# A change to a kernel

A Trainium2 kernel in raw Bass. Each change is traced through the code before it is run; then its result is given, and at the end why.

## The inputs

From the reference program:

~~~python
D_MODEL = 1024
BATCH = 1
SEQ = 256
DEPTH = 1
CONV_DIM = 1024
CONV_WIDTH = 3
DIFF_HEADS = 8
DIFF_HEAD_DIM = 64
DIFF_V_DIM = 2 * DIFF_HEAD_DIM
Q_BLOCK = 128
N_BUCKETS = 32
MAX_DISTANCE = 128
MEM_LEN = 256
CROSS_HEADS = 4
CROSS_HEAD_DIM = D_MODEL // CROSS_HEADS
PEER_HEADS = 8
N_KEYS = 128
N_EXPERTS = N_KEYS * N_KEYS
PEER_TOPK = 16
PEER_DK = 256
PEER_DK_HALF = PEER_DK // 2
PEER_CHUNK = 128
IN_SPLITS = [CONV_DIM, CONV_DIM, CONV_DIM,
             DIFF_HEADS * 2 * DIFF_HEAD_DIM,
             DIFF_HEADS * 2 * DIFF_HEAD_DIM,
             DIFF_HEADS * DIFF_V_DIM,
             D_MODEL, D_MODEL]
IN_COLS = sum(IN_SPLITS)
DEPTH_2 = 2
N_A = DEPTH_2 // 2
N_B = DEPTH_2 - N_A
HEAD_DIM = 64
MIX_WIDTH = D_MODEL
MEM_HEADS = 4
MEM_WIDTH = MEM_HEADS * HEAD_DIM
MAIN_WIDTH = MIX_WIDTH - MEM_WIDTH
POOL_WINDOWS = (2, 4, 8, 16)
POOL_GROUPS = len(POOL_WINDOWS)
POOL_GROUP_DIM = MAIN_WIDTH // POOL_GROUPS
SWA_Q_HEADS = MAIN_WIDTH // HEAD_DIM
WINDOW = 128
def setup_inputs(seed=0):
    out = dict(first_inputs(seed))
    for name, value in second_inputs(seed + 1).items():
        if name != "x":
            out[name + "_2"] = value
    return out
def setup_inputs(seed=0):
    import zlib
    import numpy as np
    out = dict(_drawn_inputs(seed))
    spreads = {}
    factors = {'lambda_q1': 5.273,
     'lambda_k2': 8.0,
     'subln_g': 6.29,
     'norm_cross_g': 8.0,
     'norm_mem_g': 8.0,
     'norm_ffn_g': 8.0,
     'w_pq': 3.941,
     'sub_keys': 3.964,
     'peer_u': 4.354,
     'peer_v': 3.938,
     'norm_mix_2': 4.254,
     'pool_scale_2': 4.228,
     'kv_norm_2': 8.0,
     'k_norm_2': 8.0,
     'q_norm_2': 23.104,
     'mem_norm_2': 8.0,
     'mem_q_norm_2': 8.0,
     'mem_k_norm_2': 8.0,
     'sinks_2': 64.0,
     'norm_mlp_2': 5.459}
    for name, (base, spread) in spreads.items():
        noise = np.random.default_rng([zlib.crc32(name.encode()), seed]).standard_normal(out[name].shape)
        drawn = base * np.exp(spread * noise) if base else spread * noise
        out[name] = __import__('jax').numpy.asarray(drawn.astype(out[name].dtype))
    for name, factor in factors.items():
        out[name] = (out[name] * factor).astype(out[name].dtype)
    return out
~~~

## The kernel

This version passes the check below. Parts that the changes do not touch are left out, as marked.

~~~python
import math
from contextlib import ExitStack
import numpy as np
import concourse.bass as bass
from concourse import mybir
F32 = mybir.dt.float32
F32R = mybir.dt.float32r
I32 = mybir.dt.int32
U32 = mybir.dt.uint32
ALU = mybir.AluOpType
ACT = mybir.ActivationFunctionType
AX = mybir.AxisListType
P = 128
D = 1024
S = 256
KC = D // P
TB = S // P
CW = 512
HEADS = 8
HD = 64
# ... lines 21 to 26 left out
PAIRS = PH * TOPK
# ... lines 28 to 30 left out
POOL_WINDOWS = (2, 4, 8, 16)
# ... lines 32 to 53 left out
CHUNKS = (["q", "q", "k", "k", "v", "v", "cx", "cx", "cc", "cc", "cb", "cb", "gc", "gc", "ga", "ga"]
          + ["ck", "ck", "cv", "cv", "cout", "cout", "aout", "aout", "mixo", "mixo"]
          + ["cq", "cq", "co", "co", "pq", "pq", "pq", "pq"]
          + ["mkva", "mkvb", "ina", "ina", "outa", "outa"] + ["upa"] * 8 + ["downa"] * 8
          + ["kvb", "inb", "inb", "outb", "outb"] + ["upb"] * 8 + ["downb"] * 8)
NCHUNK = len(CHUNKS)
NHALF = 2 * NCHUNK
WIDE = ("v", "cv", "mixo", "co", "outa", "outb", "downa", "downb")
MEMORY = ("mkva", "mkvb")
PAIRED = ("q", "k", "cx", "ck", "cq", "upa", "upb")
# ... lines 64 to 69 stand in the diff
SPARE = 2 * CHUNKS.index("pq") % RAW
def ring():
    first, later = 2 * CHUNKS.index("pq"), 2 * CHUNKS.index("ina")
    slot, turn, before = [], [], []
# ... lines 74 to 86 left out
ROOT_LATER = ("cross", "ffn", "mlpa", "mixb", "mlpb")
ROOTED = [n for n in FIRST_CHUNK if n not in ROOT_LATER]
# ... lines 89 to 94 left out
def plan():
    lin, last, misc, early = {}, {}, {}, {}
    lin_uses, misc_uses = [0] * 4, [0] * 4
    def place(where, uses, key, bank=None):
        bank = len(where) % 4 if bank is None else bank
        where[key] = 4 * uses[bank] + bank
        uses[bank] += 1
# ... lines 102 to 136 left out
    def m(*name):
        place(misc, misc_uses, name, len(misc) % 2 if name[0] == "sc" else None)
# ... lines 139 to 145 left out
        for key in between:
# ... lines 147 to 173 left out
    for h in range(PH):
        m("sc", h)
    for l in "ab":
        for j in range(4):
# ... lines 178 to 184 stand in the diff
    norm("mlpa")
    norm("mixb")
    m("kr")
    for j in range(2):
# ... lines 189 to 192 left out
    return lin, last, misc, early
def build(nc, x_in, mem_in, mem2_in, wstream, experts, vecs_in, bc_in, final_g, rel_in, keys_in, pool_in,
          consts_in, onehot_in, cnt_in, scratch, out):
    LIN, LAST, MISC, EARLY = plan()
    ctx = ExitStack()
    with ctx:
# ... lines 199 to 201 left out
        def sem(name):
            sems[name] = ctx.enter_context(nc.semaphore(name))
            return sems[name]
# ... lines 205 to 210 left out
        op_hi, op_lo = op[:, 0], op[:, 1]
# ... lines 212 to 218 left out
        ident = consts[:, 0:P]
        mean128 = consts[:, P:2 * P]
        mean64 = consts[:, 2 * P:3 * P]
        iota16 = consts[:, 3 * P:3 * P + TOPK]
        def part(at, *shape):
            n = int(np.prod(shape))
            v = arena[:, at:at + n]
            if len(shape) == 2:
                v = v.rearrange("p (a b) -> p a b", a=shape[0])
            if len(shape) == 3:
                v = v.rearrange("p (a b c) -> p a b c", a=shape[0], b=shape[1])
            if len(shape) == 4:
                v = v.rearrange("p (a b c d) -> p a b c d", a=shape[0], b=shape[1], c=shape[2])
            return v
        prob = part(18432, 4, TB, S)
        prob_t = part(20480, 2, 2 * S)
        root_diag = part(18432, TB, P)
# ... lines 236 to 243 left out
        bias = part(14336, HEADS, S)
# ... lines 245 to 252 left out
        junk = part(16384, KC, S)
# ... lines 254 to 256 left out
        keys = raw[:, SPARE, :, :].rearrange("p a (b k) -> p (a b) k", b=2)
        rows = part(0, GSLOTS, 2 * D)
        score = part(16384, TB, 2 * PH, NKEYS)
        staged = [part(at, 2, S) for at in 2 * [19456, 19968] + 2 * [16384, 16896]]
# ... lines 261 to 266 stand in the diff
        raw2 = part(13568, KC, S)
        q_swa = part(0, 2, KC, S)
        k_swa = part(4096, 2, S)
        sqk = part(13568, 4, S)
# ... lines 271 to 273 left out
        query_root = part(17664, 4, 8)
# ... lines 275 to 278 left out
        gfin = part(16384, D)
        x_gained = part(17408, D)
# ... lines 281 to 312 left out
        small = sb("small", [P, 16])
# ... lines 314 to 319 left out
        norm_hi = sem("norm_hi")
        norm_lo = sem("norm_lo")
# ... lines 322 to 325 left out
        half_done = sem("half_done")
        first_block_done = sem("first_block_done")
        lin_free = [sem(f"lin_free{i}") for i in range(4)]
        misc_full = sem("misc_full")
        misc_free = [sem(f"misc_free{i}") for i in range(4)]
# ... lines 331 to 341 left out
        scores_ready = sem("scores_ready")
        gfin_in = sem("gfin_in")
        pool_in_s = sem("pool_in_s")
        alibi_in = sem("alibi_in")
# ... lines 346 to 351 stand in the diff
        v_zeros = sem("v_zeros")
        query_gains = sem("query_gains")
        out_s = sem("out_s")
        dve_chain = sem("dve_chain")
# ... lines 356 to 361 left out
        root_ready = sem("root_ready")
# ... lines 363 to 389 left out
        acc_used = sem("acc_used")
# ... lines 391 to 398 left out
        def lin_bank(key):
            return banks[LIN[key] % 4]
        def misc_bank(key):
            return banks[4 + MISC[key] % 4]
        def wait_lin(eng, key):
            if key in EARLY:
                eng.wait_ge(first_block_done, EARLY[key])
            else:
                eng.wait_ge(half_done, LAST[key])
        def wait_misc(eng, key):
            eng.wait_ge(misc_full, MISC_ORDER[key] + 1)
        def empty_lin(ins, key):
            ins.then_inc(lin_free[LIN[key] % 4], 1)
        def empty_misc(ins, key):
            ins.then_inc(misc_free[MISC[key] % 4], 1)
        def lin_emptied(eng, key):
            eng.wait_ge(lin_free[LIN[key] % 4], LIN[key] // 4 + 1)
        def misc_emptied(eng, key):
            eng.wait_ge(misc_free[MISC[key] % 4], MISC[key] // 4 + 1)
        def gain(name):
            a, n = VEC[name]
            return vecs[:, a:a + n]
        NORMS = ["mix", "mem", "mem2", "cross", "ffn", "final", "mixa", "mlpa", "mixb", "mlpb"]
        def stats(n):
            st = stat[:, NORMS.index(n) % 2, :]
            return st[:, 0:4].rearrange("p (t j) -> p t j", t=TB), st[:, 8:10], st[:, 10:12], st[:, 12:14]
# ... lines 425 to 431 left out
        def norm_pairs(n, k=0):
            return 4 * OPERANDS.index((n, k))
# ... lines 434 to 437 left out
        n_units = n_items = 0
        for kind, items, group in (("diff", HEADS, 2), ("cross", CROSS_HEADS, 1), ("mema", MEM_HEADS, 1),
                                   ("swa", SWA_HEADS, 1), ("memb", MEM_HEADS, 1)):
# ... lines 441 to 447 stand in the diff
            ins.then_inc(ready, 1)
        def point(eng, name):
            eng.wait_ge(ready, POINTS.index(name) + 1)
# ... lines 451 to 460 left out
        def _(sp):
            def load(n):
# ... lines 463 to 469 left out
                sp.dma_start(r, wstream[STREAM[n]].rearrange("p (a b) -> p a b", a=KC)).then_inc(landed, 16)
# ... lines 471 to 495 left out
        def _(pool):
            pool.memset(small[:, 14:16], -0.5).then_inc(pool_chain, 1)
            pool.wait_ge(pool_chain, 1)
            def rstd(n, tb=None):
# ... lines 500 to 503 left out
                pool.tensor_tensor(rs[:, c], ms[:, c], small[:, 14:16][:, c], ALU.pow).then_inc(rstd_s, 1)
# ... lines 505 to 528 left out
            for t in (3, 4):
# ... lines 530 to 532 left out
                for level in range(last + 1):
                    dst, src, back = sums[level + 1], sums[level], POOL_WINDOWS[level] // 2
                    pool.tensor_copy(dst[:, t, 0:back], src[:, t, 0:back])
                    step(pool.tensor_tensor(dst[:, t, back:S], src[:, t, back:S], src[:, t, 0:S - back], ALU.add))
                for lo, hi, group in window_parts(t):
                    ins = pool.tensor_tensor(w0[lo:hi, t, :], sums[group + 1][lo:hi, t, :], cnt[lo:hi, t, :], ALU.mult)
# ... lines 539 to 556 left out
        def _(act):
# ... lines 558 to 563 left out
            def high_parts(upto):
                for n in range(halves[0], min(upto, NHALF)):
                    act.wait_ge(raw_in[SLOT[n]], 16 * (TURN[n] + 1))
                    if n >= HI:
                        act.wait_ge(half_done, n - HI + 1)
                    act.activation(w_hi[:, n % HI, :, :], raw[:, SLOT[n], :, :], ACT.Copy).then_inc(hi_ready, 1)
                halves[0] = max(halves[0], upto)
            def product(key):
                high_parts(LAST[key] + 2)
                wait_lin(act, key)
# ... lines 574 to 580 left out
            def high_rows(n, gain_, buf, k=0, tiles=range(4)):
                for j in tiles:
# ... lines 583 to 585 left out
                    for f in range(2):
                        t = 2 * j + f
                        e = act.activation(op_hi[:, buf, t, :], misc_bank(("xT", n, j))[:, f * S:(f + 1) * S], ACT.Copy,
                                           scale=gain(gain_)[:, t:t + 1])
                    e.then_inc(norm_hi, 1)
            def squares_and_rows(n, weight, buf, gain_=None):
                def square(c, tb):
                    lin_emptied(act, (weight, 2 * c + tb))
                    act.activation(junk[:, 4 * tb + 2 * c:4 * tb + 2 * c + 2, :],
                                   x[:, tb, c * CW:(c + 1) * CW].rearrange("p (a b) -> p a b", a=2), ACT.Square,
                                   accum_out=stats(n)[0][:, tb, c:c + 1]).then_inc(squares, 1)
# ... lines 597 to 607 left out
            def exps(kind, u):
# ... lines 609 to 618 left out
                for qb in range(TB):
                    n = seen_keys(kind, qb)
                    scale = {}
                    if kind == "cross":
                        scale = dict(scale=roots_of("cross")[:, qb:qb + 1])
                    if kind in ("mema", "swa", "memb"):
                        scale = dict(scale=query_inv.rearrange("p a b -> p (a b)")[:, query_at(kind, u, qb)])
                    e = act.activation(prob[:, r, qb, 0:n], src[:, qb, 0:n], ACT.Exp, **scale,
                                       bias=nmax[:, r, qb:qb + 1], accum_out=ssum[:, r, qb:qb + 1])
# ... lines 628 to 644 left out
            def attention(kind, items, group, lag, fill=(), between=None, after=None, begun=False):
# ... lines 646 to 651 left out
                for i in range(items):
# ... lines 653 to 660 left out
                    elif after:
                        free_prob(kind, i + lag, group)
                        exps(after, i + lag - items)
                    if i < len(fill) and fill[i]:
# ... lines 665 to 675 stand in the diff
                e = act.activation(dst, src, ACT.Copy, scale=scale) if scale is not None \
                    else act.activation(dst, src, ACT.Copy)
                empty_lin(e, key)
            sum_squares("mix", x, lambda tb: act.wait_ge(x_in_s[tb], 16))
            high_parts(1)
            act.wait_ge(vecs_in_s, 16)
            high_rows("mix", "mix", 0)
            point(act, "zeros")
            for j in range(4):
# ... lines 685 to 688 left out
                chain(act, act.activation(q_half[0:HD, 0, 2 * j:2 * j + 2, :], src[0:HD], ACT.Copy,
                                          scale=HD ** -0.5), act_chain)
                act.activation(q_half[HD:P, 1, 2 * j:2 * j + 2, :], src[HD:P], ACT.Copy, scale=HD ** -0.5)\
                   .then_inc(queries_ready, 1)
            act.wait_ge(squares, squares_of("mix"))
# ... lines 694 to 722 left out
            act.activation(small[:, 2:4], small[:, 0:2], ACT.Exp).then_inc(lam_exps, 1)
# ... lines 724 to 733 left out
            def gate_sigmoid(name, dst):
                for j in range(4):
                    lin_emptied(act, (name, j))
                act.activation(dst[:, :, :], dst[:, :, :], ACT.Sigmoid).then_inc(gates_ready, 1)
# ... lines 738 to 743 left out
            act.activation(sub_mean, means, ACT.Identity, bias=small[0:HEADS, 8:9]).then_inc(sub_means, 1)
# ... lines 745 to 776 left out
            act.sem_inc(gelu_ready, 1)
# ... lines 778 to 797 left out
            def weigh_rows(k):
                s = k % GSLOTS
                act.wait_ge(dot_ready, k + 2)
                act.activation(gact[:, s:s + 2], dots[:, s:s + 2], ACT.Gelu,
                               scale=stats("ffn")[3][:, k // PAIRS:k // PAIRS + 1]).then_inc(gelu_ready, 1)
                act.wait_ge(gelu_ready, k // 2 + 2)
                act.wait_ge(row_free, k + 2)
                for e in range(2):
                    at = k % PAIRS + e
                    act.activation(wact[:, s + e:s + e + 1], gact[:, s + e:s + e + 1], ACT.Copy,
                                   scale=weight[:, k // PAIRS, at:at + 1]).then_inc(wact_ready, 1)
                act.wait_ge(wact_ready, k + 2)
                for e in range(2):
                    act.activation(diag[:, s + e, :], ident, ACT.Copy, scale=wact[:, s + e:s + e + 1])\
                       .then_inc(diag_ready, 1)
            def square_block(n, tb, src, dst):
                act.activation(dst, src, ACT.Square, accum_out=stats(n)[1][:, tb:tb + 1]).then_inc(squares, 1)
            def high_block(tb, j):
                for f in range(2):
# ... lines 817 to 823 stand in the diff
                wait_misc(act, key)
                if l == 1 and j == 0:
                    act.wait_ge(hf_ready, 2)
                for f in range(2):
                    t = 2 * j + f
                    e = act.activation(mem_hi[l][:, t, :], misc_bank(key)[:, f * S:(f + 1) * S], ACT.Copy,
                                       scale=gain("mem2" + "ab"[l])[:, t:t + 1])
                e.then_inc(norm_hi, 1)
# ... lines 832 to 839 left out
            def root_memory(l):
                key = ("mkr", "ab"[l])
                wait_misc(act, key)
                empty_misc(act.activation(mem_root[:, 2 * l:2 * l + 2, :],
                                          misc_bank(key).rearrange("p (a b) -> p a b", a=2), ACT.Sqrt,
                                          bias=small[:, 9:10]), key)
            def memory_work(k):
# ... lines 847 to 863 left out
                if k == 148:
                    act.wait_ge(norm_lo, norm_pairs("mem2", 1) + 4)
# ... lines 866 to 876 left out
            for n in range(TB * PH):
                for j in range(0, TOPK, 2):
# ... lines 879 to 882 left out
                    if n == TB * PH - 1 and j == 10:
                        act.wait_ge(early_turned, 1)
                        for i in range(4):
                            e = high_block(0, i)
                        e.then_inc(early_hi, 1)
                if n == PH - 1:
                    act.dma_start(gfin, bass.AP(final_g.tensor, 0, [[0, P], [1, D]])).then_inc(gfin_in, 16)
                if n == PH:
                    act.wait_ge(acc_used, 2)
                    square_block("final", 0, x[:, 0, :], x_gained)
# ... lines 893 to 908 stand in the diff
                                          bias=small[:, 9:10]), key)
            def mlp(l):
                wt = "up" + l
                for j in range(16):
                    high_parts(LAST[(wt, 2 * j)] + HI)
                    h = hidden[:, 2 * j:2 * j + 2, :]
                    lin_emptied(act, (wt, 2 * j))
                    lin_emptied(act, (wt, 2 * j + 1))
                    chain(act, act.activation(h, h, ACT.Relu), act_chain)
                    act.activation(h, h, ACT.Square).then_inc(hidden_ready, 1)
            def pool_high(g, j):
                t = 3 * g + j
                wait_misc(act, ("pool", g, j))
                act.activation(op_hi[:, 1, t, :], misc_bank(("pool", g, j))[:, 0:S], ACT.Copy,
                               scale=gain("pool")[:, t:t + 1]).then_inc(pool_hi, 1)
# ... lines 924 to 931 left out
            def query_roots(key, j):
                wait_misc(act, key)
                if key[0] == "qr":
                    by_token(key, j, ACT.Sqrt)
                    return
                empty_misc(act.activation(query_root[:, j, :], misc_bank(key)[:, 0:8], ACT.Sqrt,
                                          bias=small[:, 9:10]), key)
            def by_token(key, j, f):
                act.wait_ge(eps_ready, 1)
                for tb in range(TB):
                    c = slice(4 * tb, 4 * tb + 4)
                    e = act.activation(query_root[:, j, c], misc_bank(key)[:, c], f, bias=small[:, tb:tb + 1])
                empty_misc(e, key)
# ... lines 945 to 956 stand in the diff
            pool_high(0, 1)
            exps("mema", 3)
            high_parts(LAST[("ina", 3)] + 1)
# ... lines 960 to 963 left out
            high_parts(LAST[("ina", 3)] + 2)
# ... lines 965 to 978 left out
            for tb in range(TB):
                for c in range(2):
                    e = act.activation(v_swa[:, tb, :, c, c * HD:(c + 1) * HD], v[:, tb, :, c, :], ACT.Copy,
                                       scale=roots_of("mixb")[:, tb:tb + 1])
            empty_lin(e, ("kvb", 1))
            lin_emptied(act, ("kvb", 0))
            act.activation(sqk[:, 0:2, :], k_swa[:, :, :], ACT.Square).then_inc(head_sq, 1)
# ... lines 986 to 1010 left out
        def _(pe):
            state = {"half": 0, "misc": 0}
            def fill_misc(key):
                assert MISC_ORDER[key] == state["misc"], key
                state["misc"] += 1
                j = MISC[key]
                if j >= 4:
                    pe.wait_ge(misc_free[j % 4], j // 4)
                return misc_bank(key)
            def lin_bank_free(key):
                j = LIN[key]
                if j >= 4:
                    pe.wait_ge(lin_free[j % 4], j // 4)
            def half_chunk(by_feature, src, hi_made=None, lo_made=None, first=True, last=True, between=None,
# ... lines 1025 to 1034 left out
                for ks in (range(4), range(4, KC)) if amid else (range(KC),):
                    if amid and ks[0]:
                        amid()
                    for r in range(2):
                        if r and between:
                            between()
                        for turn, (w, a) in enumerate(((hi, op_hi), (lo, op_hi), (hi, op_lo))):
                            if r == 0 and turn == 1:
                                pe.wait_ge(lo_ready, n + 1)
                            for kc in ks:
# ... lines 1045 to 1053 left out
                                mm = pe.matmul(lin_bank(key)[:, tokens_], l, m, start=start, stop=stop,
                                               skip_group_check=bool(amid) or not (first and last))
# ... lines 1056 to 1085 left out
            def paired_half(src, hi_made=None, lo_made=None, amid=None):
# ... lines 1087 to 1091 left out
                for ks in (range(4), range(4, KC)) if amid else (range(KC),):
# ... lines 1093 to 1095 left out
                    for r in range(2):
# ... lines 1097 to 1103 left out
                        for kc in ks:
                            if r == 0 and hi_made:
                                hi_made(kc)
                                pe.matmul(high, hi[:, kc, f], op_hi[:, src, kc, :], start=(kc == 0), stop=False,
                                          skip_group_check=True)
# ... lines 1109 to 1355 left out
            pe.wait_ge(raw_in[SPARE], 16 * SLOT[:2 * CHUNKS.index("pq")].count(SPARE) + 16)
            scores_of_keys(0)
            pe.sem_inc(row_free, GSLOTS)
# ... lines 1359 to 1362 left out
            def turn_block(tb, src):
                mms = []
                for j in range(4):
                    for f in range(2):
                        at = (2 * j + f) * P
                        mm = pe.matmul(misc_bank(("xT", "mixa", j))[:, f * S + tb * P:f * S + (tb + 1) * P],
                                       src[:, at:at + P], root_diag[:, tb, :], start=True, stop=True,
                                       skip_group_check=True)
                    mms.append(mm)
                return mms
            def memory_turns(l):
                for j in range(4):
# ... lines 1375 to 1377 left out
                    if j == 0 and l == 0:
                        pe.wait_ge(raw_in[SPARE], 16 * SLOT[:2 * CHUNKS.index("pq")].count(SPARE) + 32)
                        pe.wait_ge(root_ready, TB * ROOTED.index("mem2") + TB)
                    for tb in range(TB):
# ... lines 1382 to 1385 left out
                        if tb == TB - 1:
                            mm.then_inc(misc_full, 1)
# ... lines 1388 to 1392 left out
            def memory_means(l):
# ... lines 1394 to 1396 left out
                pe.matmul(b, mean64, mem_sq[:, 2 * l:2 * l + 2, :], start=True, stop=True).then_inc(misc_full, 1)
# ... lines 1398 to 1424 left out
            for tb in range(TB):
                sums = row_sums[tb]
                for k in range(tb * PAIRS, (tb + 1) * PAIRS):
                    s = k % GSLOTS
                    at = k % PAIRS
                    pe.wait_ge(diag_ready, k + 1)
                    for n in range(2):
                        mm = pe.matmul(sums[:, n, :], diag[:, s, :], rows[:, s, D + n * CW:D + (n + 1) * CW],
                                       start=(at == 0), stop=(at == PAIRS - 1), skip_group_check=True)
# ... lines 1434 to 1439 stand in the diff
                            fill_misc(("xT", "mixa", j))
                        pe.wait_ge(root_ready, TB * ROOTED.index("mixa") + 1)
                        turn_block(0, x[:, 0, :])[-1].then_inc(early_turned, 1)
            def mlp(l, last_turns, next_norm=None):
# ... lines 1444 to 1446 left out
                for g in range(4):
                    k = dict(first=(g == 0), last=(g == 3))
                    if g == 3 and next_norm:
                        return product_and_norm((g + 1) % 2, "down" + l, next_norm, **split_made(f"hidden{l}{g}"), **k)
# ... lines 1451 to 1461 stand in the diff
                    for f in range(2):
                        at = 4 * tb + 2 * f
                        mm = pe.matmul(b[:, at:at + 2], sq2[:, t0 + f, tb * P:(tb + 1) * P], mean64[:, 0:P:HD],
# ... lines 1465 to 1470 stand in the diff
            half_chunk(True, 0, between=query_means_a)
            half_chunk(True, 0)
            def pool_block(g, j):
                if g == 0 and j == 0:
                    point(pe, "pool0")
# ... lines 1476 to 1485 left out
                mm.then_inc(misc_full, 1)
# ... lines 1487 to 1530 left out
            for c in range(2):
                for tb in range(TB):
                    at = c * S + tb * P
                    mm = pe.matmul(b[:, at:at + P], mean128, root_diag[:, tb, :], start=False, stop=True,
                                   skip_group_check=True)
            mm.then_inc(misc_full, 1)
# ... lines 1537 to 1563 left out
        def _(dve):
            def do(ins):
                chain(dve, ins, dve_chain)
# ... lines 1567 to 1572 left out
            def low_parts(upto):
                for n in range(halves[0], min(upto, NHALF)):
                    dve.wait_ge(hi_ready, n + 1)
                    if n >= LO:
                        dve.wait_ge(half_done, n - LO + 1)
                    dve.tensor_tensor(w_lo[:, n % LO, :, :], raw[:, SLOT[n], :, :],
                                      w_hi[:, n % HI, :, :].bitcast(F32), ALU.subtract).then_inc(lo_ready, 1)
                halves[0] = max(halves[0], upto)
            def product(key):
                low_parts(LAST[key] + 1)
                wait_lin(dve, key)
# ... lines 1584 to 1590 left out
            def rows2(ap):
                return ap.rearrange("p (a b) -> p a b", a=2)
# ... lines 1593 to 1600 left out
            def low_row(n, gain_, buf, j, k=0, last=True):
                dve.wait_ge(norm_hi, norm_pairs(n, k) + j + 1)
                for f in range(2):
                    t = 2 * j + f
                    ins = dve.scalar_tensor_tensor(op_lo[:, buf, t, :], misc_bank(("xT", n, j))[:, f * S:(f + 1) * S],
# ... lines 1606 to 1610 left out
                    dve.sem_inc(misc_free[MISC["xT", n, j] % 4], 1)
# ... lines 1612 to 1627 left out
            def add_piece(weight, j, times=None):
# ... lines 1629 to 1632 left out
                if times is None:
                    ins = dve.tensor_tensor(xs, lin_bank(key), xs, ALU.add)
                else:
                    ins = dve.scalar_tensor_tensor(xs, lin_bank(key), times[:, tb:tb + 1], xs, ALU.mult, ALU.add)
# ... lines 1637 to 1652 left out
            def maxima(kind, u, bias_ap=None, sink=None):
# ... lines 1654 to 1658 left out
                if bias_ap is not None:
                    for qb in range(TB):
                        n = seen_keys(kind, qb)
                        ins = dve.tensor_tensor(prob[:, r, qb, 0:n], b[:, qb, 0:n], bias_ap[:, S - n:S], ALU.add)
# ... lines 1663 to 1671 left out
                if kind == "cross":
                    do(ins)
                    ins = dve.tensor_tensor(nmax[:, r, :], nmax[:, r, :], stats("cross")[3], ALU.mult)
# ... lines 1675 to 1782 left out
            empty_misc(dve.tensor_copy(bias_row, misc_bank(("bias",))[0:8, 0:BIAS_ROW]), ("bias",))
# ... lines 1784 to 1947 left out
            def add_rows(tb):
                dve.wait_ge(row_free, GSLOTS + (tb + 1) * PAIRS)
                for n in range(2):
                    xs = x[:, tb, n * CW:(n + 1) * CW]
                    dve.tensor_tensor(xs, row_sums[tb][:, n, :], xs, ALU.add).then_inc(acc_used, 1)
            def memory_low(l, j):
                key = ("xT", "mem2" + "ab"[l], j)
                dve.wait_ge(norm_hi, norm_pairs("mem2", l) + j + 1)
                if j == 0:
                    dve.wait_ge(hf_ready, 2) if l == 0 else dve.wait_ge(half_done, LAST[("mkva", 1)])
                for f in range(2):
                    t = 2 * j + f
                    ins = dve.scalar_tensor_tensor(mem_lo[l][:, t, :], misc_bank(key)[:, f * S:(f + 1) * S],
                                                   gain("mem2" + "ab"[l])[:, t:t + 1], mem_hi[l][:, t, :].bitcast(F32),
                                                   ALU.mult, ALU.subtract)
                ins.then_inc(norm_lo, 1)
                dve.wait_ge(norm_lo, norm_pairs("mem2", l) + j + 1)
                dve.sem_inc(misc_free[MISC[key] % 4], 1)
# ... lines 1966 to 1971 left out
            def memory_work(k):
# ... lines 1973 to 1977 left out
                if k == 84:
                    low_parts(LAST[("mkva", 1)])
                if k in (89, 91, 93, 95):
                    memory_low(0, (k - 89) // 2)
                if k == 120:
                    low_parts(LAST[("mkvb", 0)])
                if k == 132:
                    low_parts(LAST[("mkvb", 1)])
                if k in (135, 137, 139, 141):
# ... lines 1987 to 1992 stand in the diff
            for h in range(AHEAD):
                dve.wait_ge(scores_ready, h + 1)
                top_experts(0, h)
                low_parts(LAST[("pq", 2 + h)])
            for n in range(TB * PH):
# ... lines 1998 to 2018 left out
                if n == PH + 3:
                    dve.wait_ge(gfin_in, 16)
                    dve.wait_ge(rstd_s, roots_before(("final", 0)) + 1)
                    at_point(dve.scalar_tensor_tensor(x[:, 0, :], x[:, 0, :], stats("final")[3][:, 0:1], gfin,
                                                      ALU.mult, ALU.mult), "h0")
                if n == PH + 4:
                    mean_of_block("mixa", 0, 2)
                if n == PH + 6:
                    dve.wait_ge(rstd_s, roots_before(("mixa", 0)) + 1)
                    dve.tensor_scalar(root_diag[:, 0, :], ident, stats("mixa")[3][:, 0:1], None, ALU.mult)\
                       .then_inc(root_ready, 1)
            def low_block(tb, j):
                for f in range(2):
# ... lines 2032 to 2038 stand in the diff
            for j in range(4):
# ... lines 2040 to 2052 stand in the diff
            mean_of_block("mixa", 1, 4)
            dve.wait_ge(rstd_s, roots_before(("mixa", 1)) + 1)
# ... lines 2055 to 2069 stand in the diff
                do(dve.tensor_copy(dst[:, t:t + 1, 0:back], src[:, t:t + 1, 0:back]))
                do(dve.tensor_tensor(dst[:, t:t + 1, back:S], src[:, t:t + 1, back:S], src[:, t:t + 1, 0:S - back],
                                     ALU.add))
            def windows(t, point_=None):
                last = (t * P + P - 1) // POOL_GROUP
                sums = u_pool, w0, w1, w0, w1
# ... lines 2076 to 2079 left out
                ins = dve.tensor_tensor(w0[:, t, :], w0[:, t, :], u_pool[:, t, :], ALU.subtract)
                at_point(ins, point_) if point_ else do(ins)
            def pool_low(g, j):
                t, key = 3 * g + j, ("pool", g, j)
                dve.wait_ge(pool_hi, t + 1)
                empty_misc(dve.scalar_tensor_tensor(op_lo[:, 1, t, :], misc_bank(key)[:, 0:S],
                                                    gain("pool")[:, t:t + 1],
                                                    op_hi[:, 1, t, :].bitcast(F32), ALU.mult, ALU.subtract), key)
            def query_inverses(key, j):
                misc_emptied(dve, key)
                do(dve.reciprocal(query_inv[:, j, :], query_root[:, j, :]))
# ... lines 2091 to 2101 stand in the diff
                    lo = HD * (h % 2)
                    return lo, lo + HD, 1, t0 + h // 2, S
                return f
            def take_memory_head(h):
                take("mema", h, half_tile(SWA_TILES))
# ... lines 2107 to 2112 stand in the diff
            pool_low(0, 0)
            pool_low(0, 1)
            low_parts(LAST[("ina", 3)] + 1)
            normalise("mema", 2)
            take_memory_head(0)
            normalise("mema", 3)
# ... lines 2119 to 2125 stand in the diff
            take_memory_head(3)
            pool_low(1, 1)
            pool_low(1, 2)
            def mlp(l):
                rs = add_and_take("out" + l, "mlp" + l, "mlp" + l, 0)
                do(dve.tensor_tensor(stats("mlp" + l)[1], rs, rs, ALU.mult))
                up_done = LAST[("up" + l, 31)]
                for g in range(4):
                    if g < 2:
                        sum_tiles("up" + l, range(6) if g == 0 else range(6, 16), hidden)
                    dve.wait_ge(hidden_ready, 16 * "ab".index(l) + 4 * (g + 1))
# ... lines 2137 to 2146 left out
            dve.memset(v_swa[:, :, :, 1, 0:HD], 0.0).then_inc(v_zeros, 1)
# ... lines 2148 to 2150 left out
            dve.tensor_scalar(small[:, 0:TB], stats("mixb")[2], 1e-6, None, ALU.mult).then_inc(eps_ready, 1)
# ... lines 2152 to 2156 left out
            dve.tensor_scalar(small[:, 11:12], gain("mqnb"), HD ** -0.5, None, ALU.mult).then_inc(query_gains, 1)
# ... lines 2158 to 2208 left out
    columns = {"mix": tiles(i["norm_mix_g"][0]), "cross": tiles(i["norm_cross_g"][0]),
               "mem": tiles(i["norm_mem_g"][0]), "ffn": tiles(i["norm_ffn_g"][0]),
               "mixa": tiles(i["norm_mix_2"][0]), "mixb": tiles(i["norm_mix_2"][1]),
               "mlpa": tiles(i["norm_mlp_2"][0]), "mlpb": tiles(i["norm_mlp_2"][1]), "kv": tiles(i["kv_norm_2"]),
               "mem2a": tiles(i["mem_norm_2"][0]), "mem2b": tiles(i["mem_norm_2"][1]),
               "conv": tiles(i["conv_w"][0]), "subln": i["subln_g"][0].reshape(P, 1),
# ... lines 2215 to 2262 left out
~~~

## The check

Each version is built for the chip and then run in the instruction-level simulator with its race detector on. The run must end, and the outputs must be finite and agree with the reference within bounds. A version can fail by a data race, a semaphore race, a deadlock, NaN or inf, wrong values, a read of memory that it has not written, or a refusal by the build. The simulator fills memory that was never written with NaN and refuses most reads of bytes that still belong to an earlier tile.

## Change 1, to the kernel above

~~~diff
--- before.py
+++ after.py
@@ -64,6 +64,7 @@
 FIRST_CHUNK = {"mix": CHUNKS.index("q"), "mem": CHUNKS.index("ck"), "cross": CHUNKS.index("cq"),
                "ffn": CHUNKS.index("pq"), "mem2": CHUNKS.index("mkva"), "mixa": CHUNKS.index("ina"),
                "mlpa": CHUNKS.index("upa"), "mixb": CHUNKS.index("kvb"), "mlpb": CHUNKS.index("upb")}
+MIXA_GAIN = ("mixa", "mix")
 STREAM = list(range(NHALF))
 _at = 2 * CHUNKS.index("ina")
 STREAM[_at:_at + 4] = [_at + 3, _at, _at + 1, _at + 2]
@@ -178,7 +179,9 @@
             place(misc, misc_uses, ("xT", "mem2" + l, j), j % 2)
     for i, l in enumerate("ab"):
         place(misc, misc_uses, ("mkr", l), i)
+    place(misc, misc_uses, ("gf",), 2)
     norm("mixa")
+    m("rho")
     m("mqr", "a")
     for name in MIXER_A:
         m(*name)
@@ -261,6 +264,7 @@
         u_pool = part(0, SWA_TILES, S)
         win = part(2048, 2, SWA_TILES, S)
         cnt = part(5120, SWA_TILES, S)
+        root_row = part(11520, P)
         pool_w = part(6656, 2 * len(POOL_BLOCKS), P)
         mq_half = part(8448, 2, 2, S)
         sq2 = part(11520, KC, S)
@@ -346,6 +350,7 @@
         slope_diags = sem("slope_diags")
         late_windows = sem("late_windows")
         memory_roots = sem("memory_roots")
+        inputs_taken = sem("inputs_taken")
         eps_ready = sem("eps_ready")
         key_eps = sem("key_eps")
         swa_out = sem("swa_out")
@@ -441,7 +446,7 @@
             UNIT0[kind], ITEM0[kind] = n_units, n_items
             n_units += items * group
             n_items += items
-        POINTS = ["zeros", "kmem_a", "kmem_b", "h0", "xg", "mq", "pool0", "pool5", "k_swa"]
+        POINTS = ["zeros", "kmem_a", "kmem_b", "h0", "gains", "xg", "mq", "rho", "pool0", "pool5", "k_swa"]
         def at_point(ins, name):
             assert POINTS[count.setdefault("point", 0)] == name, name
             count["point"] += 1
@@ -665,11 +670,8 @@
                         fill[i]()
                     if kind in ("diff", "mema"):
                         turned(kind, i)
-            def copy_lin(key, dst, scale=None, ahead=True):
-                if ahead:
-                    product(key)
-                else:
-                    wait_lin(act, key)
+            def copy_lin(key, dst, scale=None):
+                product(key)
                 src = lin_bank(key)
                 if len(dst.shape) == 3:
                     src = src.rearrange("p (a b) -> p a b", a=2)
@@ -817,7 +819,7 @@
                     t = 2 * j + f
                     e = act.activation(op_hi[:, 0, t, tb * P:(tb + 1) * P],
                                        misc_bank(("xT", "mixa", j))[:, f * S + tb * P:f * S + (tb + 1) * P], ACT.Copy,
-                                       scale=gain("mixa")[:, t:t + 1])
+                                       scale=gain(MIXA_GAIN[tb])[:, t:t + 1])
                 return e
             def memory_high(l, j):
                 key = ("xT", "mem2" + "ab"[l], j)
@@ -893,16 +895,17 @@
                 if n == PH + 3:
                     point(act, "h0")
                     square_block("mixa", 0, x[:, 0, :], x_gained)
+            point(act, "gains")
+            for j in range(4):
+                wait_misc(act, ("xT", "mixa", j))
+                high_block(1, j).then_inc(norm_hi, 1)
             act.wait_ge(acc_used, 4)
             square_block("final", 1, x[:, 1, :], xn[:, 0, :])
+            high_parts(LAST[("ina", 1)])
             point(act, "xg")
             square_block("mixa", 1, x_gained, xn[:, 1, :])
             act.dma_start(pool_w, pool_in.rearrange("p (a b) -> p a b", b=P)).then_inc(pool_in_s, 16)
             act.dma_start(cnt[:, :, :], cnt_in.rearrange("p (a b) -> p a b", a=SWA_TILES)).then_inc(pool_in_s, 16)
-            for j in range(4):
-                wait_misc(act, ("xT", "mixa", j))
-                high_block(1, j).then_inc(norm_hi, 1)
-            high_parts(LAST[("ina", 1)])
             def roots(key, dst):
                 wait_misc(act, key)
                 empty_misc(act.activation(dst, misc_bank(key).rearrange("p (a b) -> p a b", a=2), ACT.Sqrt,
@@ -945,12 +948,25 @@
             point(act, "mq")
             take_queries(("ina", 0), slice(6, 8), mq_half, small[:, 10:11])
             high_parts(LAST[("ina", 0)] + 2)
-            query_roots(("mqr", "a"), 0)
-            copy_lin(("ina", 1), u_pool[:, 0:2, :])
-            copy_lin(("ina", 2), u_pool[:, 2:4, :])
+            wait_misc(act, ("rho",))
+            empty_misc(act.activation(root_row, misc_bank(("rho",))[:, 0:P], ACT.Copy, scale=float(P)), ("rho",))
+            key = ("mqr", "a")
+            wait_misc(act, key)
+            point(act, "rho")
+            act.activation(query_root[:, 0, 0:4], misc_bank(key)[:, 0:4], ACT.Sqrt, bias=small[:, 9:10])
+            empty_misc(act.activation(query_root[:, 0, 4:8], misc_bank(key)[:, 4:8], ACT.Sqrt, bias=small[:, 13:14]),
+                       key)
+            def take_inputs(i):
+                wait_lin(act, ("ina", i))
+                src = lin_bank(("ina", i)).rearrange("p (a b) -> p a b", a=2)
+                act.activation(u_pool[:, 2 * i - 2:2 * i, 0:P], src[:, :, 0:P], ACT.Copy).then_inc(inputs_taken, 1)
+            high_parts(LAST[("ina", 1)] + 2)
+            take_inputs(1)
+            high_parts(LAST[("ina", 2)] + 2)
+            take_inputs(2)
             exps("mema", 0)
             exps("mema", 1)
-            copy_lin(("ina", 3), u_pool[:, 4:6, :], ahead=False)
+            take_inputs(3)
             exps("mema", 2)
             turned("mema", 0)
             pool_high(0, 0)
@@ -1434,6 +1450,13 @@
                     mm.then_inc(row_free, 1)
                     if k == 5 * TOPK - 2:
                         token_rows_of(1)
+                    if k == 200:
+                        pe.wait_ge(gfin_in, 16)
+                        b = fill_misc(("gf",))
+                        for t in range(KC):
+                            mm = pe.matmul(b[:, 2 * t:2 * t + 2], gfin[:, t * P:(t + 1) * P], ident[:, 0:2],
+                                           start=True, stop=True, skip_group_check=True)
+                        mm.then_inc(misc_full, 1)
                     memory_work(k)
                     if k == TB * PAIRS - 8:
                         for j in range(4):
@@ -1451,11 +1474,14 @@
                     tokens((g + 1) % 2, **split_made(f"hidden{l}{g}"), **k)
                     tokens((g + 1) % 2, **k)
             pe.wait_ge(early_lo, 1)
-            point(pe, "xg")
-            pe.wait_ge(root_ready, TB * ROOTED.index("mixa") + 2)
-            for mm in turn_block(1, x_gained):
-                mm.then_inc(misc_full, 1)
-            pe.wait_ge(acc_used, 4)
+            for c in range(2):
+                pe.wait_ge(acc_used, 3 + c)
+                for j in (2 * c, 2 * c + 1):
+                    for f in range(2):
+                        at = (2 * j + f) * P
+                        mm = pe.transpose(misc_bank(("xT", "mixa", j))[:, f * S + P:(f + 1) * S], x[:, 1, at:at + P],
+                                          ident)
+                    mm.then_inc(misc_full, 1)
             def query_means(key, t0):
                 b = fill_misc(key)
                 for tb in range(TB):
@@ -1465,6 +1491,9 @@
                                        start=True, stop=True, skip_group_check=True)
                 mm.then_inc(misc_full, 1)
             def query_means_a():
+                pe.wait_ge(root_ready, TB * ROOTED.index("mixa") + 2)
+                b = fill_misc(("rho",))
+                pe.matmul(b[:, 0:P], mean128, root_diag[:, 1, :], start=True, stop=True).then_inc(misc_full, 1)
                 pe.wait_ge(head_sq, 3)
                 query_means(("mqr", "a"), 6)
             half_chunk(True, 0, **normed("mixa"))
@@ -1987,6 +2016,12 @@
                     memory_low(1, (k - 135) // 2)
                 if k in (184, 186):
                     norm_memory((k - 184) // 2)
+                if k == 206:
+                    wait_misc(dve, ("gf",))
+                    at_point(dve.tensor_tensor(gain("mix"), misc_bank(("gf",))[:, 0:2 * KC:2], gain("mixa"), ALU.mult),
+                             "gains")
+                    point(dve, "gains")
+                    dve.sem_inc(misc_free[MISC["gf",] % 4], 1)
                 if k == 224:
                     low_parts(LAST[("mkvb", 1)] + 1)
             low_parts(LAST[("pq", 1)])
@@ -2032,7 +2067,7 @@
                     t, c = 2 * j + f, slice(tb * P, (tb + 1) * P)
                     ins = dve.scalar_tensor_tensor(op_lo[:, 0, t, c],
                                                    misc_bank(("xT", "mixa", j))[:, f * S + tb * P:f * S + (tb + 1) * P],
-                                                   gain("mixa")[:, t:t + 1], op_hi[:, 0, t, c].bitcast(F32),
+                                                   gain(MIXA_GAIN[tb])[:, t:t + 1], op_hi[:, 0, t, c].bitcast(F32),
                                                    ALU.mult, ALU.subtract)
                 return ins
             dve.wait_ge(early_hi, 1)
@@ -2040,13 +2075,22 @@
                 ins = low_block(0, j)
             ins.then_inc(early_lo, 1)
             add_rows(1)
+            for j in range(4):
+                dve.wait_ge(norm_hi, norm_pairs("mixa") + j + 1)
+                low_block(1, j).then_inc(norm_lo, 1)
+                dve.wait_ge(norm_lo, norm_pairs("mixa") + j + 1)
+                dve.sem_inc(misc_free[MISC["xT", "mixa", j] % 4], 1)
             dve.wait_ge(gfin_in, 16)
             dve.wait_ge(acc_used, 4)
             at_point(dve.tensor_tensor(x_gained, x[:, 1, :], gfin, ALU.mult), "xg")
             mean_of_block("final", 1, 3)
             final_root, mixa_root = stats("final")[3][:, 1:2], stats("mixa")[3][:, 1:2]
+            do(dve.memset(mq_half[HD:P, 0, :, :], 0.0))
+            do(dve.memset(mq_half[0:HD, 1, :, :], 0.0))
+            at_point(dve.tensor_scalar(small[:, 10:11], gain("mqna"), HD ** -0.5, None, ALU.mult), "mq")
             dve.wait_ge(rstd_s, roots_before(("final", 1)) + 1)
             do(dve.tensor_tensor(small[:, 12:13], final_root, final_root, ALU.mult))
+            low_parts(LAST[("ina", 1)])
             dve.wait_ge(squares, squares_of("ffn") + 4)
             ss = stats("mixa")[1][:, 1:2]
             do(dve.tensor_tensor(ss, ss, small[:, 12:13], ALU.mult))
@@ -2055,15 +2099,16 @@
             dve.tensor_scalar(root_diag[:, 1, :], ident, mixa_root, final_root, ALU.mult, ALU.mult)\
                .then_inc(root_ready, 1)
             do(dve.tensor_scalar(x[:, 1, :], x_gained, final_root, None, ALU.mult))
-            for j in range(4):
-                dve.wait_ge(norm_hi, norm_pairs("mixa") + j + 1)
-                low_block(1, j).then_inc(norm_lo, 1)
-                dve.wait_ge(norm_lo, norm_pairs("mixa") + j + 1)
-                dve.sem_inc(misc_free[MISC["xT", "mixa", j] % 4], 1)
-            low_parts(LAST[("ina", 1)])
-            do(dve.memset(mq_half[HD:P, 0, :, :], 0.0))
-            do(dve.memset(mq_half[0:HD, 1, :, :], 0.0))
-            at_point(dve.tensor_scalar(small[:, 10:11], gain("mqna"), HD ** -0.5, None, ALU.mult), "mq")
+            at_point(dve.tensor_scalar(small[:, 13:14], stats("mixa")[2][:, 1:2], stats("final")[2][:, 1:2], 1e-6,
+                                       ALU.mult, ALU.mult), "rho")
+            def root_inputs(i):
+                key = ("ina", i)
+                wait_lin(dve, key)
+                misc_emptied(dve, ("rho",))
+                dve.wait_ge(inputs_taken, i)
+                empty_lin(dve.tensor_tensor(u_pool[:, 2 * i - 2:2 * i, P:S], rows2(lin_bank(key))[:, :, P:S],
+                                            root_row.unsqueeze(1).broadcast_to([P, 2, P]), ALU.mult), key)
+                lin_emptied(dve, key)
             dve.wait_ge(pool_in_s, 32)
             w0, w1 = win[:, 0], win[:, 1]
             def window(dst, src, t, back):
@@ -2091,11 +2136,11 @@
                 do(dve.tensor_scalar(query_neg[:, j, :], query_inv[:, j, :], -1.0, None, ALU.mult))
             low_parts(LAST[("ina", 1)] + 1)
             query_inverses(("mqr", "a"), 0)
-            lin_emptied(dve, ("ina", 1))
+            root_inputs(1)
             windows(0)
             windows(1)
             low_parts(LAST[("ina", 2)] + 1)
-            lin_emptied(dve, ("ina", 2))
+            root_inputs(2)
             windows(2, "pool0")
             def half_tile(t0):
                 def f(h):
@@ -2107,6 +2152,7 @@
             maxima("mema", 0)
             maxima("mema", 1)
             normalise("mema", 0)
+            root_inputs(3)
             maxima("mema", 2)
             normalise("mema", 1)
             maxima("mema", 3)
@@ -2119,7 +2165,6 @@
             pool_low(0, 2)
             take_memory_head(1)
             pool_low(1, 0)
-            lin_emptied(dve, ("ina", 3))
             windows(SWA_TILES - 1, "pool5")
             low_parts(LAST[("ina", 3)] + 2)
             take_memory_head(2)
~~~

### Trace

1. The hunks in order.
- `MIXA_GAIN = ("mixa", "mix")`: a gain name per token block.
- `plan`: `("gf",)` pinned to misc bank 2 before `norm("mixa")`, and `("rho",)` between it and `("mqr","a")`.
- `root_row = part(11520, P)`; semaphore `inputs_taken`; points `gains` and `rho`.
- `copy_lin` loses `ahead`; `high_block` takes its gain by block.
- ACT: `high_block(1, j)` moves ahead of the squares, behind point `gains`; `high_parts(LAST[("ina",1)])` moves ahead of `xg`.
- ACT: `root_row` copy, split square root with `small[:, 13:14]`, `take_inputs` for columns 0:P of `u_pool`.
- PE: gain matmuls at k == 200; transposes of raw `x[:, 1]` replace `turn_block(1, x_gained)`; a `rho` matmul in `query_means_a`.
- DVE: gain product at k == 206, `low_block(1, j)` earlier, `mq` earlier, `small[:, 13:14]`, `root_inputs` for columns P:S.

2. Algebra of block 1. The operand becomes x·gf·g_mixa, without rho = final_root·mixa_root. At k == 200, `matmul(b[:, 2t:2t+2], gfin[:, tP:(t+1)P], ident[:, 0:2])` gives out[m, n] = gfin[n, 128t+m]. Column 2t therefore holds the final gain of tile t by feature. `[:, 0:2*KC:2]` reads columns 0, 2, …, 14, eight values, matching the eight columns of `mixa` and `mix`. Block 0 is already final-normalised and keeps `mixa`. This closes.

3. Is rho restored for every `ina` half? Halves 1, 2 and 3 go to `u_pool` tiles 0:2, 2:4 and 4:6, and columns P:S are multiplied by `root_row`. `mean128` times the diagonal gives rho_n/128 on every partition, and `scale=float(P)` restores rho_n. Half 0 is the memory queries, which are normalised: q_true/sqrt(ms_true+eps) equals q/sqrt(ms+eps/rho²). 1/rho² is the product of the two `stats(...)[2]` entries, and `small[:, 13:14]` is that product times 1e-6. The mixa mean is taken after `ss` is scaled by final_root², so the factors agree. Query means put tb = 1 in columns 4:8, where bias 13 is used. `final` and `mixa` have NORMS indices 5 and 6, hence different `stat` rows. `small[:, 14:16]` holds -0.5 and is not touched. Values close.

4. Bank of `gf` at k = 200. The pinning of `sc`, `mem2` and `mkr` to banks 0 and 1 raises a question: are misc banks 2 and 3 holding row sums? At k = 248 four `xT mixa` tiles are live together while `row_sums[1]` still accumulates, and passing code did that, so only `row_sums[0]` could be there. Its reads are `add_rows(0)`, giving `acc_used` 2. ACT waits `acc_used` 2 at n == PH, before it weighs row 200, and PE waits `diag_ready` 201 before the fill. The chain DVE, ACT, PE closes the hazard. `gfin` is covered by `gfin_in` 16.

5. Does the k = 200/206 pair deadlock? DVE at k = 206 waits for PE at k = 200. PE needs `diag_ready` 201; ACT for row 200 needs `dot_ready` 202 and `row_free` 202, which counts GSLOTS in advance. DVE has issued dots up to about 205 by then. Nothing in that chain needs DVE beyond 206. The bank is released by `sem_inc` after `point(dve, "gains")`, so the read has finished. `MISC_ORDER` is left out; in placement order `gf` follows `mkr b`, and `norm_memory(1)` at DVE k = 186 needs the latter before PE reaches 200. Closed on the printed lines.

6. Old readers of `gain("mix")`. They belong to the first norm, far earlier; ACT and DVE reach block 1 only after `gains` (`point(act, "gains")`, `point(dve, "gains")`). The point order in the DVE stream is h0 (n = 11), gains (k = 206, n = 12), xg, mq, rho, pool0, as in the list.

7. Transposes. PE waits `early_lo`, so ACT and DVE have left these banks for block 0. `acc_used` 3 covers features 0:512, i.e. j = 0, 1; `acc_used` 4 covers j = 2, 3. The output is columns f·S+P:(f+1)·S, beside block 0's data. By the Trainium skill's PSUM page, a start clears only `has_written` bits and not data, and nothing accumulates, so block 0 stays. `misc_full` rises once per j. ACT then high part, `norm_hi`, DVE low part, `norm_lo`, `misc_free`: each once per j.

8. WAR on `x[:, 1]`. DVE later writes `x_gained*final_root` there. PE's reads are behind `misc_full`, then `norm_hi`, which DVE awaited four times; ACT's `square_block("final", 1, ...)` is behind the `squares` wait. Closed.

9. `query_root` at 17664 lies inside `x_gained` (17408 to 18432). ACT may now reach it earlier, since the product no longer needs the root. Does it overwrite data that DVE still reads? The last DVE read is inside `do(...)`, ahead of `at_point(..., "rho")`, and ACT executes `point(act, "rho")` before the first square root. `take_queries` writes `mq_half` at 8448 and `sq2[6:8]` from 13056, away from it. Closed.

10. `root_diag[:, 1]` (18560 to 18688) lies in `prob` slot 0 and PE now reads it later. ACT's `exps("mema", 0)` comes after `wait_misc(act, ("rho",))`, so that read is complete. `root_row` occupies 11520 to 11648, tile 0 of `sq2`; queries A use tiles 6 and 7. The old expert rows were consumed before any `ina` product. Some arena views are left out, so no more can be said.

11. Product supply. `half_done` reaches LAST when a half is finished, so with ina 0 = half a, LAST[ina 1] = a+2. `low_parts(a+2)` supplies a+1; a is already supplied by `low_parts(LAST[("mkvb", 1)] + 1)` at k == 224. ACT's `high_parts(LAST[("ina",1)])` stands before its `xg` wait and supplies a+1. PE can run half a without roots. In half a+1 it stops in `query_means_a` for the mixa root, which depends on ACT squares and Pool but not on that PE half. `high_parts(LAST[("ina",1)] + 2)` and `low_parts(LAST[("ina",2)] + 1)` both reach a+3 before `root_inputs(3)`.

12. Misc rotation after the change: `xT mixa` 0..3, `rho`, `mqr`. `rho` waits for tile 0's release and `mqr` for tile 1's, both from DVE's early `low_block`. ACT frees `rho` before it waits for `mqr`. PE fills `mqr` after `head_sq` 3, which ACT gave earlier in `take_queries`. No cycle.

13. Splitting a lin bank. ACT copies 0:P and increments `inputs_taken`; DVE waits for i before reading P:S of the same bank, so no two engines share it. Only DVE does `empty_lin`, so `lin_free` still rises once. A reader using `lin_emptied` gets ACT's half through DVE's wait. Waiters in Pool are left out. The `rho` wait precedes each `root_row` read. Shapes are [P, 2, 128] for all three operands.

14. `root_inputs(3)` stands after `normalise("mema", 0)`; ACT's `take_inputs(3)` stands after `exps("mema", 1)`, needing only `maxima` 1, which DVE issued before. ACT's place for half 3 is unchanged. `windows(5)` lost its `lin_emptied`, but `root_inputs(3)` ends with that wait.

15. No fault was found. The riskiest new accesses are the `query_root` write over `x_gained`, closed by `point(act, "rho")`, and the `gf` fill of bank 2, closed by ACT's `acc_used` wait ahead of `diag_ready` 201. What remains is in left-out lines: `MISC_ORDER`, Pool's waits and the other arena views. The forecast is that the version passes.

Verdict before the run: it passes the check (chance of passing: 82 in 100).

### Result

The version passed the check. It also gave the right result on a Trainium2 chip.

## Why change 1 passed

A near version failed with a data race:

~~~text
PsumBankConflict: PSUM bank conflict (core 0): DVE READ(banks0) and the earlier Activation READ(banks0) both use PSUM bank 1, partitions 0-31, and nothing orders them: the earlier instruction is Activation instruction #948 and engine DVE is only synchronized with Activation instructions through #946.
Prior Instruction I-3334 : ACT Activation wait:S[half_done]>=74 out=[dt.float32@arena_set:[[21508, 128], [256, 2], [1, 128]]] in=[dt.float32@banks0_set+512:[[1024, 128], [256, 2], [1, 128]], 0, 1, 0] func=ActivationFunctionType.Copy  update:S[inputs_taken]++1
[cut]
~~~

From that version to this one:

~~~diff
--- before.py
+++ after.py
@@ -2106,8 +2106,8 @@
                 wait_lin(dve, key)
                 misc_emptied(dve, ("rho",))
-                do(dve.tensor_tensor(u_pool[:, 2 * i - 2:2 * i, P:S], rows2(lin_bank(key))[:, :, P:S],
-                                     root_row.unsqueeze(1).broadcast_to([P, 2, P]), ALU.mult))
                 dve.wait_ge(inputs_taken, i)
-                dve.sem_inc(lin_free[LIN[key] % 4], 1)
+                empty_lin(dve.tensor_tensor(u_pool[:, 2 * i - 2:2 * i, P:S], rows2(lin_bank(key))[:, :, P:S],
+                                            root_row.unsqueeze(1).broadcast_to([P, 2, P]), ALU.mult), key)
+                lin_emptied(dve, key)
             dve.wait_ge(pool_in_s, 32)
             w0, w1 = win[:, 0], win[:, 1]
~~~

The easiest place to break was one linear bank read by two engines. For each of `ina` 1, 2 and 3, ACT's `take_inputs` copies columns 0:P and DVE's `root_inputs` scales columns P:S of the same bank. `wait_lin` only shows that PE has finished, and `misc_emptied(dve, ("rho",))` only covers ACT's earlier `root_row` copy. Neither orders DVE behind ACT's copy.

`dve.wait_ge(inputs_taken, i)`, placed before the `tensor_tensor`, does. ACT increments that semaphore once per `take_inputs`, on the copy itself.

The near version issued the same `tensor_tensor` first and waited afterwards. Its message names I-3334, an ACT Copy from `banks0_set+512` with `wait:S[half_done]>=74` and `update:S[inputs_taken]++1`. That is `take_inputs`; with output offset 0 it is likely the call for `ina` 1. DVE was synchronised only through Activation instruction #946, while the copy is #948. The DVE instruction is cut from the message, but it is likely the `root_inputs` read.

The rule comes from the Trainium skill's PSUM page and from the message. Two engines may not use one bank and quadrant at once, two reads included, even at disjoint columns.

`empty_lin` now sits on DVE's read, after ACT's has completed, so PE's refill is ordered behind both. The passing version also ran correctly on the chip; the near version's behaviour on a chip is not run.

The trace in hindsight. Step 13 decided it: it sets DVE's wait for i before its read of the shared bank, which is the line the near version misplaced. Step 15 ranks the `query_root` write and the `gf` fill as riskier and does not list this bank.

Steps that rested on left-out lines or a guess: 3 (that `stats(...)[2]` holds the mean with its epsilon), 4 (which banks `row_sums` takes), 5 ("up to about 205", and `MISC_ORDER`), 10 (other arena views), 12 (ACT's `head_sq` count inside `take_queries`) and 13 (Pool's waiters).

The pass settles for the simulator that the `MISC_ORDER` assertion holds, that the new waits form no deadlock and that the rescaled values agree. The chip's right result supports the values there.

To carry over. When a change splits the read of one PSUM bank and quadrant between ACT and DVE, check that the second engine waits on the first one's completion before its own read, even for disjoint columns; a wait placed only before the bank's release is too late.
